# A change to a kernel

A Trainium2 kernel in Tile. Each change is traced through the code before it is run; then its result is given, and at the end why.

## The inputs

From the reference program:

~~~python
D_MODEL = 1024
BATCH = 1
SEQ = 512
DEPTH = 2
N_EVEN = (DEPTH + 1) // 2
N_ODD = DEPTH // 2
RMS_EPS = 1e-6
MLA_HEADS = 8
MLA_NOPE = 64
MLA_ROPE = 32
MLA_V = 64
Q_LORA = 384
KV_LORA = 256
ROPE_BASE = 10000.0
Q_BLOCK = 128
MLA_OUT = MLA_HEADS * MLA_V
MLA_COLS = Q_LORA + KV_LORA + MLA_ROPE
RWKV_HEAD = 64
RWKV_DIM = D_MODEL // 2
RWKV_HEADS = RWKV_DIM // RWKV_HEAD
DECAY_LORA = 64
AAA_LORA = 64
GATE_LORA = 128
RWKV_GN_EPS = RWKV_HEAD * 1e-5
RWKV_COLS = 3 * RWKV_DIM + DECAY_LORA + AAA_LORA + GATE_LORA
IN_EVEN = MLA_COLS + RWKV_COLS
MIX_EVEN = MLA_OUT + RWKV_DIM
HG_K = 128
HG_HEADS = D_MODEL // HG_K
HG_V = D_MODEL // HG_HEADS
HG_QK_DIM = HG_HEADS * HG_K
HG_V_DIM = HG_HEADS * HG_V
HG_CHUNK = 32
IN_ODD = 2 * HG_QK_DIM + 2 * HG_V_DIM
FFN_HIDDEN = -(-8 * D_MODEL // (3 * 256)) * 256
kernel_name = 'hybrid_mla_rwkv7_hgrn2_adaln'
_first_inputs = setup_inputs
~~~

The reference program's inputs, by name, type and shape:

~~~text
x: float32 [1, 512, 1024]
c: float32 [1, 1024]
positions: int32 [1, 512]
ada_w: float32 [2, 1024, 6144]
ada_b: float32 [2, 6144]
norm_mix: float32 [2, 1024]
norm_ffn: float32 [2, 1024]
w_in_even: float32 [1, 1024, 2464]
mla_q_norm: float32 [1, 384]
mla_w_uq: float32 [1, 384, 768]
mla_kv_norm: float32 [1, 256]
mla_w_ukv: float32 [1, 256, 1024]
rwkv_mu: float32 [1, 1792]
rwkv_w0: float32 [1, 512]
rwkv_w2: float32 [1, 64, 512]
rwkv_a0: float32 [1, 512]
rwkv_a2: float32 [1, 64, 512]
rwkv_g2: float32 [1, 128, 512]
rwkv_k_k: float32 [1, 512]
rwkv_k_a: float32 [1, 512]
rwkv_r_k: float32 [1, 8, 64]
rwkv_ln_w: float32 [1, 512]
rwkv_ln_b: float32 [1, 512]
w_out_even: float32 [1, 1024, 1024]
w_in_odd: float32 [1, 1024, 4096]
hg_lb_logits: float32 [2, 1024]
hg_out_norm: float32 [1, 128]
w_out_odd: float32 [1, 1024, 1024]
ffn_w_gate: float32 [2, 1024, 2816]
ffn_w_up: float32 [2, 1024, 2816]
ffn_w_down: float32 [2, 2816, 1024]
final_norm: float32 [1024]
~~~

## The kernel

This version passes the check below. Parts that the changes do not touch are left out, as marked.

~~~python
from contextlib import ExitStack
from itertools import cycle
import numpy as np
import concourse.bass as bass
import concourse.tile as tile
from concourse import mybir
F32 = mybir.dt.float32
F32R = mybir.dt.float32r
I32 = mybir.dt.int32
NX = 2
MJ, MK = 2, 1
HEAD_OUT = (1, 2, 2, 3)
ADA_A = [1, 2, 1, 0]
ADA_H = [1, 3, 2, 2, 5, 2, 1, 4]
BF16 = mybir.dt.bfloat16
U8 = mybir.dt.uint8
AF = mybir.ActivationFunctionType
ALU = mybir.AluOpType
AX = mybir.AxisListType
PSUM = bass.MemoryType.PSUM
P = 128
T = 512
D = 1024
KT = 8
NB = 4
HID = 2816
HT = 22
C_DEC = float(np.exp(-0.5))
EPS = 1e-6
SCALE = 96.0 ** -0.5
NEG = -1.0e30
TWO_PI = 6.283185307179586
PI2_A = 6.28125
MAGIC = 12582912.0
def _cut(v, bits):
    m, e = np.frexp(v)
    return float(np.ldexp(np.floor(m * 2.0 ** bits), e - bits))
PI2_B = _cut(TWO_PI - PI2_A, 11)
PI2_C = float(np.float32(TWO_PI - PI2_A - PI2_B))
INV_FREQ = np.array([
    1.0, 0.5623413324356079, 0.3162277638912201, 0.17782793939113617, 0.10000000149011612,
    0.05623412877321243, 0.03162277862429619, 0.017782794311642647, 0.009999999776482582,
    0.005623413249850273, 0.003162277862429619, 0.0017782794311642647, 0.0010000000474974513,
    0.000562341301701963, 0.0003162277862429619, 0.00017782794020604342], np.float32)
class Cols:
    def __init__(self):
        self.at, self.n = {}, 0
    def add(self, name, n):
        self.at[name] = (self.n, n)
        self.n += n
PRM = Cols()
for _n, _k in (("ada_b", 96), ("norm_mix", 16), ("norm_ffn", 16), ("final_norm", 8),
               ("q_norm", 3), ("kv_norm", 2), ("mu", 14), ("w0", 4), ("a0", 4), ("k_k", 4),
               ("k_a", 4), ("r_k", 4), ("ln_b", 4), ("ln_w", 4), ("lb", 16), ("out_norm", 1)):
    PRM.add(_n, _k)
CST = Cols()
for _n, _k in (("ident", 128), ("cent", 128), ("BB", 128), ("B2", 2), ("invf", 1), ("phase", 1)):
    CST.add(_n, _k)
MSK = Cols()
for _n, _k in (("rw", 256), ("hg", 80), ("diag", 32)):
    MSK.add(_n, _k)
def _const_arrays():
    c = np.zeros((P, CST.n), np.float32)
    m = np.zeros((P, MSK.n), np.float32)
    i = np.arange(P)
    def put(a, cols, name, v):
        o, n = cols.at[name]
        a[:, o:o + n] = v
    put(c, CST, "ident", np.eye(P))
    causal = np.where(np.arange(T)[None] <= i[:, None] + 3 * P, 0.0, NEG).astype(np.float32)
    put(c, CST, "BB", i[:, None] // 64 == i[None] // 64)
    put(c, CST, "cent", np.eye(P) - (i[:, None] // 64 == i[None] // 64) / 64.0)
    e = (i[:64, None] % 32 == i[None] % 32).astype(np.float32)
    put(c, CST, "B2", np.stack([i < 64, i >= 64], 1))
    f = np.concatenate([INV_FREQ, INV_FREQ, -INV_FREQ, INV_FREQ])
    put(c, CST, "invf", np.concatenate([f, f])[:, None])
    ph = np.concatenate([np.full(32, np.pi / 2), np.zeros(32)])
    put(c, CST, "phase", np.concatenate([ph, ph])[:, None])
    s, t = i[:, None] % 64, i[None] % 64
    even = np.where(i[None] < 64, s <= t, s < t)
    odd = np.where(i[None] < 64, s < t, s <= t)
    put(m, MSK, "rw", np.concatenate([even, odd], 1))
    s = i[:, None]
    lv = []
    s, j = s % 32, np.arange(32)
    for b in (1, 2, 4, 8, 16):
        tr = j[(j // b) % 2 == 1][None]
        lv.append((s // b + 1 == tr // b) & ((s // b) % 2 == 0))
    put(m, MSK, "hg", np.concatenate(lv, 1))
    put(m, MSK, "diag", s == j[None])
    return c, m, e, causal
def _build(tc, I, out, dbg=None):
    nc = tc.nc
    with ExitStack() as ctx:
        _body(ctx, tc, nc, I, out, dbg or {})
def _body(ctx, tc, nc, I, out, dbg):
    V, S_, G, TE = nc.vector, nc.scalar, nc.gpsimd, nc.tensor
    cnt = [0]
    def nm(s):
        cnt[0] += 1
        return f"{s}_{cnt[0]}"
    def pools(stack, *specs, space=None):
        def make(bufs, n=T, dt=F32):
            tag = nm("p")
            kw = {"space": space} if space else {}
            pool = stack.enter_context(tc.tile_pool(name=tag, bufs=bufs, **kw))
            return lambda d=None: pool.tile([P, n], d or dt, tag=tag, name=nm("t"))
        return [make(*sp) if isinstance(sp, tuple) else make(sp) for sp in specs]
    cp = ctx.enter_context(tc.tile_pool(name="cp", bufs=1))
    WR, WH, WL = pools(ctx, (2, 1024), (2, 1024, F32R), (2, 1024, F32R))
    tp = ctx.enter_context(tc.tile_pool(name="tp", bufs=8))
    X_, = pools(ctx, 8)
    TB = {1: 4, 2: 4, 4: 8, 8: 6}
    def t_(n, dt=F32, own=""):
        return tp.tile([P, n], dt, tag=f"t{n}{own}", name=nm("t"), bufs=4 if own else TB[n])
    def dump(name, ap):
        if name in dbg:
            nc.sync.dma_start(out=dbg[name], in_=ap)
    def load(pool, name, n, dt=F32):
        t = pool.tile([P, n], dt, name="c_" + name)
        nc.sync.dma_start(out=t, in_=I[name])
        return t
    cond = cp.tile([P, D], F32, name="cond")
    nc.sync.dma_start(out=cond[0:1], in_=I["c"])
    xT = [X_() for _ in range(KT)]
    for k in range(KT):
        nc.sync.dma_start(out=xT[k], in_=I["xT"][k])
    prm = load(cp, "prm", PRM.n)
    cst = cp.tile([P, CST.n], F32, name="cst")
    nc.sync.dma_start(out=cst[:, :P], in_=I["cst"][:, :P])
    ones, means = cp.tile([P, 1], F32, name="ones"), cp.tile([P, 2], F32, name="means")
# ... lines 132 to 134 left out
    msk = cp.tile([P, MSK.n], U8, name="msk")
    def pr(name, j=0, n=1):
        o, _ = PRM.at[name]
        return prm[:, o + j:o + j + n]
    def cs_(name):
        o, n = CST.at[name]
        return cst[:, o:o + n]
    def mk(name, j=0, n=None):
        o, w = MSK.at[name]
        return msk[:, o + j:o + j + (n or w)]
    ident = cs_("ident")
    blk = lambda b: slice(b * P, (b + 1) * P)
    c4 = lambda t: t.rearrange("p (c t) -> p c t", c=4)
    c8 = lambda t: t.rearrange("p (c t) -> p c t", c=8)
    def split(raw, hi, lo, n=T):
        S_.copy(hi[:, :n], raw[:, :n])
        V.tensor_tensor(out=lo[:, :n], in0=raw[:, :n], in1=hi[:, :n].bitcast(F32), op=ALU.subtract)
    wsets, wnext = [(WR, WH, WL)], [0]
    def wload(ap, n, keep=False):
        wnext[0] += 1
        R, H, L = wsets[wnext[0] % len(wsets)]
        raw = R()
        nc.sync.dma_start(out=raw[:, :n], in_=ap)
        hi, lo = H(), L()
        split(raw, hi, lo, n)
        return (hi, lo, raw) if keep else (hi, lo)
    def mm3(ps, w, offs, xs, first=True, last=True):
        n = len(offs)
        hi, lo = w
        for q, o in enumerate(offs):
            xh, xl = xs[q]
            a, b = hi[:, o:o + P], lo[:, o:o + P]
            TE.matmul(ps, a, xh, start=first and q == 0, stop=False)
            TE.matmul(ps, b, xh, start=False, stop=False)
            TE.matmul(ps, a, xl, start=False, stop=last and q == n - 1)
    OFF = [k * P for k in range(KT)]
    early = []
    def dense(PA, ap, xs):
        w = early.pop(0) if early else wload(ap, len(xs) * P)
        ps = PA()
        mm3(ps, w, OFF[:len(xs)], xs)
        return ps
    def rsqrt(src, n, mul, add, cap=None, own=""):
        v = t_(n, own=own)
        V.tensor_scalar(out=v, in0=src, scalar1=mul, scalar2=add, op0=ALU.mult, op1=ALU.add)
        y = t_(n, I32, own)
        V.tensor_scalar(out=y, in0=v.bitcast(I32), scalar1=-0.5, scalar2=float(0x5F3759DF), op0=ALU.mult, op1=ALU.add)
        y = y.bitcast(F32)
        a = t_(n, own=own)
        V.scalar_tensor_tensor(out=a, in0=y, scalar=-0.5, in1=y, op0=ALU.mult, op1=ALU.mult)
        V.tensor_tensor(out=a, in0=a, in1=v, op=ALU.mult)
        z = t_(n, own=own)
        V.scalar_tensor_tensor(out=z, in0=a, scalar=1.5, in1=y, op0=ALU.add, op1=ALU.mult)
        V.tensor_tensor(out=a, in0=z, in1=z, op=ALU.mult)
        V.tensor_tensor(out=a, in0=a, in1=v, op=ALU.mult)
        V.scalar_tensor_tensor(out=v, in0=a, scalar=-10.0 / 3.0, in1=a, op0=ALU.add, op1=ALU.mult)
        V.tensor_scalar(out=v, in0=v, scalar1=0.375, scalar2=1.875, op0=ALU.mult, op1=ALU.add)
        y = t_(n, own=own)
        V.tensor_tensor(out=y, in0=z, in1=v, op=ALU.mult)
# ... lines 194 to 196 left out
    def transpose4(ps, src):
        for b in range(NB):
            TE.transpose(ps[:, blk(b)], src[:, blk(b)], ident)
    class Stats:
        def __init__(self, n, alloc):
            self.n, self.alloc, self.acc, self.last = n, alloc, None, None
        def close(self):
            V.tensor_tensor(out=self.acc, in0=self.acc, in1=self.last, op=ALU.add)
            self.last = None
        def add(self, x):
            if self.acc is None:
                self.acc = self.last
            elif self.last is not None:
                V.tensor_tensor(out=self.acc, in0=self.acc, in1=self.last, op=ALU.add)
            self.last = self.alloc()
            S_.activation(self.last, x, AF.Square)
        def end(self, PB):
            ps = PB()
            ts = [t for t in (self.acc, self.last) if t is not None]
            for t in ts:
                for b in range(NB):
                    TE.matmul(ps[:, b:b + 1], t[:, blk(b)], ones, start=t is ts[0] and b == 0,
                              stop=t is ts[-1] and b == NB - 1)
            return rsqrt(ps[:, :NB], NB, 1.0 / self.n, EPS)
    def token_bc(y, PB):
        ps = PB()
        for b in range(NB):
            TE.matmul(ps[:, blk(b)], y[:, b:b + 1].to_broadcast([P, P]), ident, start=b == 0, stop=b == NB - 1)
        return ps
    S_.activation(cond[0:1], cond[0:1], AF.Silu)
    half_b = cp.tile([P, 96], F32, name="half_b")
    V.tensor_single_scalar(out=half_b, in_=pr("ada_b", 0, 96), scalar=0.5, op=ALU.mult)
    mods = [cp.tile([P, 48], F32, name=f"mod{l}") for l in range(2)]
    gA = [[cp.tile([P, KT], F32, name=f"gA{l}{s}") for s in range(2)] for l in range(2)]
    def ada(l, j, alloc):
# ... lines 232 to 241 left out
        if q == 1:
            S_.activation(mod, a[:, 0:1], AF.Identity, bias=pr("ada_b", i))
        else:
            S_.activation(a, a, AF.Identity, bias=half_b[:, i:i + 1], accum_out=mod)
        for s, name, o in ((0, "norm_mix", 8), (1, "norm_ffn", 32)):
# ... lines 247 to 249 left out
    def mod_tile(l, s, k, rb, M_, H_):
        sh = 24 * s + k
        u = M_()
        V.scalar_tensor_tensor(out=u, in0=xT[k], scalar=gA[l][s][:, k:k + 1], in1=rb, op0=ALU.mult, op1=ALU.mult)
        b = mods[l][:, sh:sh + 1]
        hi, lo = H_(), H_()
        S_.activation(hi, u, AF.Identity, bias=b)
        V.scalar_tensor_tensor(out=lo, in0=u, scalar=b, in1=hi.bitcast(F32), op0=ALU.add, op1=ALU.subtract)
        return hi, lo
    def norm_h(l, s, y, M_, H_, PB):
        rb = token_bc(y, PB)
        return [mod_tile(l, s, k, rb, M_, H_) for k in range(KT)]
    def residual(ps, k, gate, stats):
        V.scalar_tensor_tensor(out=xT[k], in0=ps, scalar=gate, in1=xT[k], op0=ALU.mult, op1=ALU.add)
        if stats:
            stats.add(xT[k])
    def ahead(l, s, ap, nxt, xg, ps, bp, rb):
        hi, lo, raw = wload(ap, D, keep=True)
        for k in range(KT):
            mm3(ps, (hi, lo), [k * P], [xg[k]], first=k == 0, last=k == KT - 1)
# ... lines 270 to 272 left out
        b = t_(1, own="b")
        S_.copy(b, bp[:, 0:1])
        early.extend(wload(n, D) for n in nxt)
        def end():
            w = WR()
            t, rbs = w[:, :T], w[:, T:]
            S_.copy(rbs, rb)
            V.tensor_tensor(out=t, in0=ps, in1=rbs, op=ALU.mult)
            return t, b, rbs
        return end
    def scaled(l, s, k, alloc):
        g = gA[l][s][:, k:k + 1]
        hi, lo = alloc(), alloc()
        S_.activation(hi, xT[k], AF.Copy, scale=g)
        V.scalar_tensor_tensor(out=lo, in0=xT[k], scalar=g, in1=hi.bitcast(F32), op0=ALU.mult, op1=ALU.subtract)
        return hi, lo
    def ffn(l, rb, first, extra=(), nxt=None):
        with ExitStack() as st:
            M_, A_, AD = pools(st, 8, (22, T, F32R), (2, 1024))
            PA = lambda: next(banks)()
            todo = list(extra)
            due = [0.0]
            def more(n):
                due[0] += n
                while todo and due[0] >= 1:
                    due[0] -= 1
                    ada(*todo.pop(0), AD)
# ... lines 300 to 304 left out
            for half in range(2):
                acts = []
                for j in range(half * nh, half * nh + nh):
                    sg = M_()
                    if j == 0:
                        S_.activation(sg, first[0], AF.Silu, bias=first[1])
                    else:
                        S_.activation(sg, dense(PA, I[f"fg{l}"][j], hs), AF.Silu)
                    V.tensor_tensor(out=sg, in0=dense(PA, I[f"fu{l}"][j], hs), in1=sg, op=ALU.mult)
                    hi, lo = A_(), A_()
                    split(sg, hi, lo)
                    acts.append((hi, lo))
                    more(MJ)
                for k in range(KT):
# ... lines 319 to 323 left out
                    if half and nxt is not None:
                        xg.append(scaled(l + 1, 0, k, H_))
                    more(MK)
            rb = token_bc(stats.end(PB), PB)
            return rb, ahead(l + 1, 0, nxt[0], nxt[1:], xg, PA(), PB(), rb) if nxt is not None else None
    later = iter(range(16, 40))
    def gates(n, alloc):
        for _ in range(n):
            ada(0, next(later), alloc)
    with ExitStack() as l0:
        AB, RP, M_ = pools(l0, (1, 8 * 1024), 21, 20)
        HR = lambda: M_(F32R)
        lp = l0.enter_context(tc.tile_pool(name="lp", bufs=1))
        yh = [None] * KT
        pairs = [None] * 4
        e_all = lp.tile([P, 32], F32, name="e_all")
        bv = [lp.tile([P, T], F32, name=f"bv{p}") for p in range(4)]
        causal = lp.tile([P, T], BF16, name="causal")
        trig = lp.tile([P, T], F32, name="trig")
        onesr = trig[0:1, :P]
        V.memset(onesr, 1.0)
        with ExitStack() as st:
            PC, = pools(st, 2, space=PSUM)
            for q in range(2):
                ps, cq = PC(), cond[:, q * T:(q + 1) * T]
                TE.matmul(ps, onesr, cq[0:1], start=True, stop=True)
                (V.tensor_copy if q else S_.copy)(cq, ps)
        A_all = AB()
        A5 = A_all.rearrange("p (e g w q f) -> p e g w q f", e=2, g=4, w=2, q=4)
        A4 = [A5[:, :, c // 2, c % 2] for c in range(8)]
        chunk = lambda t, c: t[c // 4][:, (c // 2 % 2) * 256 + (c % 2) * P:(c // 2 % 2) * 256 + (c % 2) * P + P]
        SCA, = pools(l0, (1, 1024))
        with ExitStack() as ph:
            RT, = pools(ph, 9)
            pp = ph.enter_context(tc.tile_pool(name="pp", bufs=1))
            omu = pp.tile([P, 14], F32, name="omu")
            V.tensor_scalar(out=omu, in0=pr("mu", 0, 14), scalar1=-1.0, scalar2=1.0, op0=ALU.mult, op1=ALU.add)
            oka = pp.tile([P, 4], F32, name="oka")
            V.tensor_scalar(out=oka, in0=pr("k_a", 0, 4), scalar1=-1.0, scalar2=1.0, op0=ALU.mult, op1=ALU.add)
            G.memset(A_all, 0.0)
            rst = pp.tile([P, T], F32, name="rst")
            G.memset(rst, 1.0)
            G.memset(c8(rst)[:, :, 0:1], 0.0)
            def shifted(j, ps, alloc):
                o = alloc()
                S_.activation(o, ps, AF.Copy, scale=omu[:, j:j + 1])
                V.scalar_tensor_tensor(out=o[:, 1:], in0=ps[:, :T - 1], scalar=pr("mu", j), in1=o[:, 1:],
                                       op0=ALU.mult, op1=ALU.add)
                return o
            hs = []
            with ExitStack() as st:
                PA, PP = pools(st, 6, 2, space=PSUM)
# ... lines 376 to 381 left out
                for k in range(KT):
                    ada(0, 8 + k, RP)
                    ada(0, k, RP)
                    hs.append(mod_tile(0, 0, k, rb, M_, HR))
                    w = wload(I["win0a"][k], 768)
                    for j in range(6):
                        mm3(ps6[j], w, [j * P], [hs[k]], first=k == 0, last=k == KT - 1)
                pre = {j: shifted(j, ps6[j], RT if j == 0 else RP if j in (1, 4) else X_) for j in (5, 4, 0, 2, 3, 1)}
            PS, PT, PO = pools(l0, 2, 1, 1, space=PSUM)
            PP, PA1, PA2 = pools(ph, 1, 1, 2, space=PSUM)
            banks = cycle((PA2, PA2, PA1))
            PA = lambda: next(banks)()
# ... lines 394 to 404 left out
            def rw_prep(p, d, wa):
                k, r, v = d["k"], d["r"], d["v"]
                zw = PT()
                TE.matmul(zw, w2a2[0:64, blk(p)], wa[0:64], start=True, stop=True)
                sw = RT()
                S_.activation(sw, zw, AF.Sigmoid, bias=pr("w0", p))
                za = PO()
                TE.matmul(za, w2a2[64:128, blk(p)], wa[64:128], start=True, stop=True)
                a = RT()
                S_.activation(a, za, AF.Sigmoid, bias=pr("a0", p))
# ... lines 415 to 440 left out
                k2 = cs
                V.tensor_scalar(out=k2, in0=a, scalar1=pr("k_a", p), scalar2=oka[:, p:p + 1],
                                op0=ALU.mult, op1=ALU.add)
                V.tensor_tensor(out=k2, in0=k2, in1=k, op=ALU.mult)
                rk = k
                V.scalar_tensor_tensor(out=rk, in0=r, scalar=pr("r_k", p), in1=k2, op0=ALU.mult, op1=ALU.mult)
                yield
                bp = PP()
                TE.matmul(bp, cs_("BB"), rk, start=True, stop=True)
                V.tensor_tensor(out=bv[p], in0=bp, in1=v, op=ALU.mult)
                S_.activation(bv[p], bv[p], AF.Identity, bias=pr("ln_b", p))
                ar, bk = [RP(), RP()], [RP(), RP()]
                g2v = lambda t, q: t[:, 256 * q:256 * q + 256].rearrange("p (g t) -> p g t", g=2)
                g4v = lambda t, q: t[:, 256 * q:256 * q + 256].rearrange("p (g w t) -> p g w t", g=2, w=2)
                inner = lambda t: t.rearrange("p (g x) -> p g x", g=2)[:, :, 64:192]
                inner4 = lambda t: t.rearrange("p (g w t) -> p g w t", g=2, w=4)[:, :, 1:3, :]
                outer = lambda t: t.rearrange("p (g w t) -> p g w t", g=2, w=4)[:, :, 0:4:3, :]
                for q in range(2):
                    V.tensor_tensor(out=inner(ar[q])[:, :, 1:], in0=g2v(kk, q)[:, :, 1:],
                                    in1=g2v(pw, q)[:, :, :P - 1], op=ALU.mult)
                    V.tensor_tensor(out=inner4(ar[q])[:, :, :, 0:1], in0=g4v(kk, q)[:, :, :, 0:1],
                                    in1=pm[:, 4 * q:4 * q + 4].rearrange("p (g w) -> p g w", g=2).unsqueeze(3),
                                    op=ALU.mult)
                    V.tensor_tensor(out=outer(ar[q]), in0=g4v(r, q), in1=g4v(pw, q), op=ALU.mult)
                V.scalar_tensor_tensor(out=kk, in0=kk, scalar=-1.0, in1=a, op0=ALU.mult, op1=ALU.mult)
                for q in range(2):
                    V.tensor_tensor(out=inner(bk[q]), in0=g2v(kk, q), in1=g2v(pi, q), op=ALU.mult)
                    V.tensor_tensor(out=outer(bk[q]), in0=g4v(k2, q), in1=g4v(pi, q), op=ALU.mult)
                pairs[p] = dict(ar=ar, bk=bk, v=v)
            sc = SCA()
            sc5 = sc.rearrange("p (j g h) -> p g h j", j=32, g=4)
            def a_mats(p):
                for hp in range(2):
                    rows = slice(64 * hp, 64 * hp + 64)
                    for w in range(2):
                        ps = (PT, PO)[w]()
                        for g in range(4):
                            c = 2 * g + w
                            TE.matmul(ps[:, blk(g)], chunk(pairs[p]["bk"], c)[rows], chunk(pairs[p]["ar"], c)[rows],
                                      start=g == 0, stop=g == 3)
                        dst = A5[:, hp, :, w, p]
                        V.copy_predicated(dst, mk("rw", P * w, P).unsqueeze(1).to_broadcast([P, 4, P]), c4(ps))
                        o = 64 - 64 * w
                        for b in range(2):
                            rr = slice(o + 32 * b, o + 32 * b + 32)
                            S_.copy(sc5[rr, :, 4 * hp + p], dst[rr, :, o + 32 * b:o + 32 * b + 32])
            proj = lambda j, alloc: pre[j] if j < 6 else shifted(j, dense(PA, I["win0"][j - 6], hs), alloc)
            wa = proj(0, RT)
            S_.activation(wa[0:64], wa[0:64], AF.Tanh)
            todo = iter(())
            for p in range(4):
                d = {}
                d["k"] = proj(2 + 3 * p, X_)
                next(todo, None)
                d["r"] = proj(3 + 3 * p, X_)
                for _ in todo:
                    pass
                if p:
                    a_mats(p - 1)
                d["v"] = proj(4 + 3 * p, RP)
                if p == 0:
                    sg = proj(1, RP)
                    S_.activation(sg, sg, AF.Sigmoid)
                todo = rw_prep(p, d, wa)
                next(todo)
                gates(ADA_A[p], RP)
            for _ in todo:
                pass
            a_mats(3)
        with ExitStack() as ph:
            RM, = pools(ph, 4)
            Rm = []
            with ExitStack() as st:
                SC, GS = pools(st, (2, 1024), (2, 256))
                tmp_, = pools(st, (2, 1024))
                PG, = pools(st, 2, space=PSUM)
                u, f = SC(), SC()
                V.transpose(u, sc)
                G.memset(f, 0.0)
                G.memset(f[:, 0:1024:33], 1.0)
                def at(t, row, col, *dims):
                    return bass.AP(tensor=t.tensor, offset=t.offset + 32 * row + col,
                                   ap=[list(t.ap[0])] + [list(d) for d in dims])
                for s in range(15):
                    n, m = 15 - s, s + 1
                    d = tmp_()[:, :2 * n * m].rearrange("p (b t m) -> p b t m", b=2, t=n)
                    V.tensor_tensor(out=d, in0=at(u, s + 1, s, (528, 2), (32, n), (0, m)),
                                    in1=at(f, s, 0, (528, 2), (0, n), (1, m)), op=ALU.mult)
                    rows = at(f, s + 1, 0, (528, 2), (32, n), (1, m))
                    V.tensor_tensor(out=rows, in0=rows, in1=d, op=ALU.add)
                y = tmp_()[:, :256].rearrange("p (t m) -> p t m", t=16)
                for m in range(0, 16, 4):
                    n = 16 - m
                    d = tmp_()[:, :64 * n].rearrange("p (t m s) -> p t m s", t=16, m=4)
                    V.tensor_tensor(out=d, in0=at(u, 16, m, (32, 16), (0, 4), (1, n)),
                                    in1=at(f, m, m, (0, 16), (1, 4), (32, n)), op=ALU.mult)
                    V.tensor_reduce(out=y[:, :, m:m + 4], in_=d, axis=AX.X, op=ALU.add)
                ya = y[:, 0:1, 0:1]
                for t in range(0, 16, 4):
                    n = t + 4
                    d = tmp_()[:, :64 * n].rearrange("p (t m s) -> p t m s", t=4, m=16)
                    V.tensor_tensor(out=d, in0=at(f, 16 + t, 16, (32, 4), (0, 16), (1, n)),
                                    in1=at(ya, 0, 0, (0, 4), (1, 16), (16, n)), op=ALU.mult)
                    V.tensor_reduce(out=at(f, 16 + t, 0, (32, 4), (1, 16)), in_=d, axis=AX.X, op=ALU.add)
                rc, tn = SCA(), SC()
                V.transpose(tn, f.rearrange("p (t m) -> p m t", t=32))
                V.transpose(rc, f)
                blocks = lambda t, g: t.rearrange("p (j g h) -> p g h j", j=32, g=4)[:, g]
                for g in range(4):
                    gp = PG()
                    for w in range(2):
                        o = 64 - 64 * w
                        for h in range(8):
                            TE.matmul(gp[o + 32:o + 64, h * 32:h * 32 + 32],
                                      A4[2 * g + w][o:o + 32, h // 4, h % 4, o + 32:o + 64],
                                      blocks(tn, g)[o:o + 32, h], start=True, stop=True,
                                      tile_position=(o, o + 32))
                    gs = GS()
                    for o in (0, 64):
                        S_.copy(gs[o + 32:o + 64], gp[o + 32:o + 64, :256])
                    wp_ = PG()
                    for o in (0, 64):
                        for h in range(8):
                            TE.matmul(wp_[o:o + 32, h * 32:h * 32 + 32], gs[o + 32:o + 64, h * 32:h * 32 + 32],
                                      blocks(rc, g)[o + 32:o + 64, h], start=True, stop=True,
                                      tile_position=(o + 32, o))
                    r = RM()
                    G.memset(r, 0.0)
                    r3 = r.rearrange("p (h t) -> p h t", h=8)
                    for o in (0, 64):
                        S_.copy(r3[o:o + 32, :, 0:32], blocks(rc, g)[o:o + 32])
                        S_.copy(r3[o + 32:o + 64, :, 32:64], blocks(rc, g)[o + 32:o + 64])
                        V.tensor_copy(r3[o:o + 32, :, 32:64],
                                      wp_[o:o + 32, :256].rearrange("p (h t) -> p h t", h=8))
                    Rm.append(r3)
            with ExitStack() as st:
                XS, YS, YN, UV, BN, SN = pools(st, 1, 2, 1, 3, 2, (2, 256))
                PX, PU, PT_ = pools(st, 2, 1, 1, space=PSUM)
                sb = SCA()
                G.memset(sb, 0.0)
                sbd = [sb[:, 512 * i:512 * i + 512] for i in range(2)]
                bd = lambda t, q: t.rearrange("p (q v) -> p q v", q=4)[64 * q:64 * q + 64, :, 64 * q:64 * q + 64]
                for p in range(4):
                    yh[4 + p] = (RP(F32R), RP(F32R))
                def natural(g):
                    ps = PT_()
                    for p in range(4):
                        TE.matmul(ps[:, blk(p)], pairs[p]["v"][:, blk(g)], cs_("cent"), start=p == 0, stop=p == 3)
                    ev, od = UV(), UV()
                    S_.copy(ev[0:64], ps[0:64])
                    S_.copy(od[64:128], ps[64:128])
                    G.memset(ev[64:128], 0.0)
                    G.memset(od[0:64], 0.0)
                    return ev, od
                h64 = lambda h: slice(64 * h, 64 * h + 64)
                e3 = e_all.rearrange("p (q c) -> p q c", q=4)
                state = [None]
                def chain(c, uv, bn):
                    w = c % 2
                    o, yo = (0, 64) if w else (64, 0)
                    orow = slice(o, o + 64)
                    ps = PX()
                    if c:
                        for p in range(4):
                            TE.matmul(ps[:, blk(p)], chunk(pairs[p]["ar"], c), sbd[c % 2][:, blk(p)],
                                      start=p == 0, stop=False)
                    for h in range(8):
                        TE.matmul(ps[orow, h64(h)], A4[c][:, h % 2, h // 2, orow], uv[:, h64(h)],
                                  start=c == 0 and h == 0, stop=h == 7, tile_position=(0, o))
                    xs = XS()
                    S_.copy(xs[orow], ps[orow])
                    ups = PU()
                    for h in range(8):
                        TE.matmul(ups[orow, h64(h)], Rm[c // 2][orow, (h % 2) * 4 + h // 2], xs[orow, h64(h)],
                                  start=h == 0, stop=h == 7, tile_position=(o, o))
                    V.tensor_copy(uv[orow], ups[orow])
                    if c < 7:
                        sps = PU()
                        for h in range(8):
                            TE.matmul(sps[64 * (h % 2):64 * (h % 2) + 64, h64(h // 2)], bn[:, h64(h)], uv[:, h64(h)],
                                      start=h < 2, stop=h >= 6, tile_position=(0, 64 * (h % 2)))
                        ec = e3[:, :, c:c + 1].to_broadcast([P, 4, 64])
                        q4 = lambda t: t.rearrange("p (q v) -> p q v", q=4)
                        new = sbd[(c + 1) % 2]
                        t = sps[:, :256]
# ... lines 626 to 628 left out
                        for q in range(2):
                            rows = slice(64 * q, 64 * q + 64)
                            V.tensor_tensor(out=bd(new, q), in0=q4(t)[rows], in1=ec[rows], op=ALU.mult)
                        if c < 6:
                            state[0] = SN()
                            V.tensor_tensor(out=q4(state[0]), in0=q4(t), in1=ec, op=ALU.mult)
                    return ps, yo
                def finish(c, uv, xy, yo, ys):
                    yrow = slice(yo, yo + 64)
                    for h in range(8):
                        TE.matmul(xy[yrow, h64(h)], A4[c][:, h % 2, h // 2, yrow], uv[:, h64(h)],
                                  start=c == 0 and h == 0, stop=h == 7, tile_position=(0, yo))
                    S_.copy(ys[yrow], xy[yrow])
                def group_norm(g, ys):
                    b8 = lambda t: t.unsqueeze(2).to_broadcast([P, 8, 64])
                    sq = YN()
                    S_.activation(sq, ys, AF.Square)
                    var = t_(8)
                    V.tensor_reduce(out=var, in_=c8(sq), axis=AX.X, op=ALU.add)
                    rs = rsqrt(var, 8, 1.0 / 64, 64e-5)
                    V.tensor_tensor(out=c8(ys), in0=c8(ys), in1=b8(rs), op=ALU.mult)
                    ps = PT_()
                    transpose4(ps, ys)
# ... lines 652 to 659 left out
                    for p in range(4):
                        hi, lo = yh[4 + p]
                        S_.copy(hi[:, blk(g)], yf[:, blk(p)])
                        V.tensor_tensor(out=lo[:, blk(g)], in0=yf[:, blk(p)], in1=hi[:, blk(g)].bitcast(F32),
                                        op=ALU.subtract)
                def keys(c):
                    ps = PT_()
                    for p in range(4):
                        TE.transpose(ps[:, blk(p)], chunk(pairs[p]["bk"], c), ident)
                    bn = BN()
                    S_.copy(bn, ps)
                    return bn
                nat = {}
                bns = {}
                done = None
                for c in range(8):
# ... lines 676 to 678 left out
                    uv = nat[c // 2][c % 2]
                    bn = keys(c) if c < 7 else None
                    xy, yo = chain(c, uv, bn)
                    if done:
# ... lines 683 to 691 left out
        V.tensor_scalar(out=ang, in0=ang, scalar1=cs_("invf"), scalar2=None, op0=ALU.mult)
        n = pos.bitcast(F32)
        def reduce(turn, consts):
            V.tensor_scalar(out=n, in0=ang, scalar1=1.0 / turn, scalar2=MAGIC, op0=ALU.mult, op1=ALU.add)
            V.tensor_scalar(out=n, in0=n, scalar1=-MAGIC, scalar2=None, op0=ALU.add)
            for c in consts:
                V.scalar_tensor_tensor(out=ang, in0=n, scalar=-c, in1=ang, op0=ALU.mult, op1=ALU.add)
        reduce(TWO_PI * 4096.0, [c * 4096.0 for c in (PI2_A, PI2_B, PI2_C)])
        reduce(TWO_PI, (PI2_A, PI2_B, PI2_C))
        V.tensor_scalar(out=ang, in0=ang, scalar1=cs_("phase"), scalar2=None, op0=ALU.add)
        reduce(TWO_PI, (TWO_PI,))
        V.tensor_scalar(out=ang, in0=ang, scalar1=3.1415925, scalar2=-3.1415925, op0=ALU.min, op1=ALU.max)
# ... lines 704 to 706 left out
        sums = PO()
        for j in range(5):
            ps = dense(PS, I["winl"][j], hs)
            gain = pr("kv_norm", j) if j < 2 else pr("q_norm", j - 2)
            hi, lo = (HR(), HR()) if j < 2 else (X_(F32R), X_(F32R))
            S_.activation(hi, ps, AF.Copy, scale=gain)
            V.scalar_tensor_tensor(out=lo, in0=ps, scalar=gain, in1=hi.bitcast(F32), op0=ALU.mult, op1=ALU.subtract)
            lat.append((hi, lo))
            sq = X_()
            S_.activation(sq, ps, AF.Square)
            if j in (0, 2):
                acc = sq
            else:
                V.tensor_tensor(out=acc, in0=acc, in1=sq, op=ALU.add)
            if j in (1, 4):
# ... lines 722 to 726 left out
        ps = dense(PS, I["winl"][5], hs)
        kr = M_()
        S_.copy(kr[0:64], ps[0:64])
        rkq = lp.tile([P, 12], F32, name="rkq")
        rs = rsqrt(sums[:, :8], 8, 1.0, EPS, own="l")
        V.tensor_copy(rkq[:, :8], rs)
        V.tensor_single_scalar(out=rkq[:, 8:12], in_=rs[:, 4:8], scalar=-SCALE, op=ALU.mult)
        V.tensor_tensor(out=kr[0:64], in0=kr[0:64], in1=trig[0:64], op=ALU.mult)
        kr4, em = PS(), M_()
        nc.sync.dma_start(out=em[0:64, :P], in_=I["E"])
        TE.matmul(kr4, em[0:64, :P], kr[0:64], start=True, stop=True)
        kT = [M_(), M_()]
        for q in range(2):
            rope = slice(64, 128) if q == 0 else slice(0, 64)
            S_.copy(kT[q][rope], kr4[rope])
        wv = wload(I["wv"], 1024)
        vn = [M_() for _ in range(NB)]
        for b in range(NB):
            ps = PS()
            for k in range(2):
                (ch, cl), cols = ckv[k], slice(k * T, (k + 1) * T)
                TE.matmul(ps, ch[:, blk(b)], wv[0][:, cols], start=k == 0, stop=False)
                TE.matmul(ps, ch[:, blk(b)], wv[1][:, cols], start=False, stop=False)
                TE.matmul(ps, cl[:, blk(b)], wv[0][:, cols], start=False, stop=k == 1)
            S_.activation(vn[b], ps, AF.Copy, scale=rkq[:, b:b + 1])
        rbk = M_()
        V.tensor_copy(c4(rbk), rkq[:, 0:4].unsqueeze(2).to_broadcast([P, NB, P]))
        ps = PO()
        transpose4(ps, rbk)
        S_.copy(rbk, ps)
        halves = [(slice(64 * q, 64 * q + 64), slice(64 - 64 * q, 128 - 64 * q)) for q in range(2)]
        mla = {}
        o_pairs = []
        def scores(h, i):
            par = h % 2
            nope, rope = halves[par]
            if i == 0 and par == 0:
# ... lines 764 to 766 left out
                for q in range(2):
                    V.tensor_tensor(out=kT[q][halves[q][0]], in0=kps[halves[q][0]], in1=rbk[halves[q][0]], op=ALU.mult)
                o_pairs.append(X_())
            if i == 0:
                qps = PS()
                mm3(qps, mla["w"], [par * 384 + k * P for k in range(3)], cq)
                qt = M_()
                S_.copy(qt[nope], qps[nope])
                V.tensor_tensor(out=qt[rope], in0=qps[rope], in1=trig[rope], op=ALU.mult)
                mla["q"], mla["sum", h] = qt, t_(4)
            nk = (i + 1) * P
            sps = PS()
            TE.matmul(sps[:, :nk], mla["q"][:, blk(i)], kT[par][:, :nk], start=True, stop=True)
            mn = t_(1)
            V.tensor_tensor_reduce(out=sps[:, :nk], in0=sps[:, :nk], in1=causal[:, 3 * P - i * P:], scale=rkq[:, 8 + i:9 + i],
# ... lines 782 to 786 left out
        def values(h, i, pt):
# ... lines 788 to 794 left out
            pT = M_()
            S_.copy(pT[:, :nk], tps[:, :nk])
            for j in range(i + 1):
                TE.matmul(ops[:, i * 64:(i + 1) * 64], pT[:, blk(j)], vn[j][:, h * 64:(h + 1) * 64],
                          start=j == 0, stop=j == i)
            if i == NB - 1:
                rc = t_(4)
                V.reciprocal(rc, mla["sum", h])
                V.tensor_tensor(out=o_pairs[h // 2].rearrange("p (b w v) -> p b w v", b=NB, w=2)[:, :, h % 2, :],
                                in0=ops[:, :256].rearrange("p (b v) -> p b v", b=NB),
                                in1=rc.unsqueeze(2).to_broadcast([P, NB, 64]), op=ALU.mult)
                if h % 2:
                    ps = PT()
                    transpose4(ps, o_pairs[h // 2])
                    hi, lo = HR(), HR()
                    S_.copy(hi, ps)
                    V.tensor_tensor(out=lo, in0=ps, in1=hi.bitcast(F32), op=ALU.subtract)
                    yh[h // 2] = (hi, lo)
                if h < 4:
                    gates(ADA_H[h], WR)
        PR, = pools(l0, 4, space=PSUM)
        xs = []
        def out_rwkv(n):
            for _ in range(n):
                k = len(xs)
                x = RP()
                nc.sync.dma_start(out=x, in_=I["xT"][k])
                ps = dense(PR, I["wo0"][k, :, T:], yh[4:])
                V.scalar_tensor_tensor(out=x, in0=ps, scalar=mods[0][:, 16 + k:17 + k], in1=x,
                                       op0=ALU.mult, op1=ALU.add)
                xs.append(x)
        before = None
        for h in range(8):
# ... lines 828 to 838 left out
        for k in range(KT):
# ... lines 840 to 843 left out
            stats.add(xT[k])
            xg.append(scaled(0, 1, k, HR if k < 6 else lambda: RP(F32R)))
        rb = token_bc(stats.end(PO), PO)
        first = ahead(0, 1, I["fg0"][0], [], xg, PR(), PT(), rb)()
    for k in range(KT):
        dump(f"x1_{k}", xT[k])
    wsets.append(pools(ctx, (2, 1024), (2, 1024, F32R), (2, 1024, F32R)))
    H_, = pools(ctx, (16, T, F32R))
    PA, PB, PC, PD = pools(ctx, 3, 2, 2, 1, space=PSUM)
    banks = cycle((PA, PC, PA, PC, PA, PD))
    rb, first = ffn(0, first[2], lambda: first, [(0, j) for j in range(40, 48)] + [(1, j) for j in range(48)],
                    [I["win1"][j] for j in range(1 + NX)])
    with ExitStack() as l1:
        M_, R_, C_, Z_, N_, D_, O_ = pools(l1, 8, 10, 8, (4, 256), (2, P), (2, P), (16, T, F32R))
        lp = l1.enter_context(tc.tile_pool(name="lp1", bufs=1))
        lb, olb = lp.tile([P, 8], F32, name="lb"), lp.tile([P, 8], F32, name="olb")
        l0_, l1_ = pr("lb", 0, 8), pr("lb", 8, 8)
        mx, e0, e1 = t_(8), t_(8), t_(8)
        V.tensor_tensor(out=mx, in0=l0_, in1=l1_, op=ALU.max)
        V.tensor_tensor(out=e0, in0=l0_, in1=mx, op=ALU.subtract)
        V.tensor_tensor(out=e1, in0=l1_, in1=mx, op=ALU.subtract)
        S_.activation(e0, e0, AF.Exp)
        S_.activation(e1, e1, AF.Exp)
        V.tensor_tensor(out=mx, in0=e0, in1=e1, op=ALU.add)
        V.reciprocal(mx, mx)
        V.tensor_tensor(out=e0, in0=e0, in1=mx, op=ALU.mult)
        V.tensor_tensor(out=e1, in0=e1, in1=mx, op=ALU.mult)
        V.tensor_tensor(out=e1, in0=e0, in1=e1, op=ALU.add)
        V.tensor_tensor(out=lb, in0=e1, in1=e0, op=ALU.subtract)
        V.tensor_scalar(out=olb, in0=lb, scalar1=-1.0, scalar2=1.0, op0=ALU.mult, op1=ALU.add)
# ... lines 874 to 876 left out
        def hg_head(h):
            w1 = lambda j: I["win1"][4 * h + j]
            f = R_()
            if h == 0:
                S_.activation(f, first[0], AF.Sigmoid, bias=first[1])
            else:
                S_.activation(f, dense(PA, w1(0), hs), AF.Sigmoid)
            V.tensor_scalar(out=f, in0=f, scalar1=olb[:, h:h + 1], scalar2=lb[:, h:h + 1],
# ... lines 885 to 889 left out
            vt = R_()
            S_.copy(vt, dense(PA, w1(2), hs))
            gt = R_()
            S_.activation(gt, dense(PA, w1(3), hs), AF.Silu)
            return h, f, kk, q, vt, gt
        def hg_mix(h, f, kk, q, vt, gt):
            at, ad = C_(), D_()
            G.memset(at, 0.0)
            G.memset(ad, 0.0)
            dps = PB()
            for c in range(NB):
                for w in range(0, P, 32):
                    sl = slice(c * P + w, c * P + w + 32)
                    TE.matmul(dps[w:w + 32, c * 32:c * 32 + 32], kk[:, sl], q[:, sl], start=True, stop=True,
                              tile_position=(0, w))
            V.copy_predicated(c4(ad), mk("diag").unsqueeze(1).to_broadcast([P, NB, 32]), c4(dps[:, :P]))
            V.tensor_tensor(out=q, in0=q, in1=f, op=ALU.mult)
            vn_ = C_()
            ps = PC()
            transpose4(ps, vt)
            S_.copy(vn_, ps)
            tot, nt = f, T
            for lv in range(7):
                b = 1 << lv
                half = lambda t, w: t.rearrange("p (n w b) -> p n w b", w=2, b=b)[:, :, w, :]
                lps = PB()
                if b < 32:
                    for c in range(NB):
                        for w in range(0, P, 32):
                            sl = slice(c * P + w, c * P + w + 32)
                            TE.matmul(lps[w:w + 32, c * 16:c * 16 + 16], kk[:, sl], half(q[:, sl], 1),
                                      start=True, stop=True, tile_position=(0, w))
                    V.copy_predicated(ad.rearrange("p (c n w b) -> p c n w b", c=4, w=2, b=b)[:, :, :, 1, :],
                                      mk("hg", 16 * lv, 16).rearrange("p (n b) -> p n b", b=b)
                                      .unsqueeze(1).to_broadcast([P, NB, 16 // b, b]),
                                      lps[:, :64].rearrange("p (c n b) -> p c n b", c=4, b=b))
                    if b == 16:
                        for w in range(0, P, 32):
                            S_.copy(c4(at)[w:w + 32, :, w:w + 32], c4(ad)[w:w + 32])
                else:
                    for w in range(0, P, 2 * b):
                        for c in range(NB):
                            o = c * P + w
                            TE.matmul(lps[w:w + b, c * b:(c + 1) * b], kk[:, o:o + b], q[:, o + b:o + 2 * b],
                                      start=True, stop=True, tile_position=(0, w))
                        S_.copy(c4(at)[w:w + b, :, w + b:w + 2 * b],
                                lps[w:w + b, :4 * b].rearrange("p (c t) -> p c t", c=4))
                n2 = nt // 2
                tv = tot[:, :nt].rearrange("p (n w) -> p n w", w=2)
                bc = lambda w: tv[:, :, w:w + 1].to_broadcast([P, n2, b])
                V.tensor_tensor(out=half(q, 1), in0=half(q, 1), in1=bc(0), op=ALU.mult)
                V.tensor_tensor(out=half(kk, 0), in0=half(kk, 0), in1=bc(1), op=ALU.mult)
# ... lines 942 to 946 left out
            transpose4(ps, kk)
            S_.copy(kn, ps)
            ops = PD()
            S = None
            for c in range(NB):
                sl = blk(c)
                TE.matmul(ops[:, sl], at[:, sl], vn_[:, sl], start=True, stop=c == 0)
                if c:
                    TE.matmul(ops[:, sl], q[:, sl], S, start=False, stop=True)
                if c < NB - 1:
# ... lines 957 to 964 left out
                    S = n
# ... lines 966 to 989 left out
    with ExitStack() as st:
        M_, = pools(st, 12)
# ... lines 992 to 995 left out
def _tiles(w, cols=None):
    k, n = w.shape
    return w.reshape(k // P, P, n // P, P).transpose(2, 1, 0, 3).reshape(n // P, P, k)
# ... lines 999 to 1022 left out
        rr = [r, r[:, swap]]
# ... lines 1024 to 1048 left out
def kernel(**inputs):
# ... lines 1050 to 1053 left out
    I = {k: nc.dram_tensor(f"in_{k}", v.shape, mybir.dt.from_np(v.dtype), kind="ExternalInput").ap()
         for k, v in arrays.items()}
    out = nc.dram_tensor("out_0", (KT, P, T), F32, kind="ExternalOutput").ap()
# ... lines 1057 to 1062 left out
~~~

## The check

Each version is built for the chip and then run in the instruction-level simulator with its race detector on. The run must end, and the outputs must be finite and agree with the reference within bounds. A version can fail by a data race, a semaphore race, a deadlock, NaN or inf, wrong values, a read of memory that it has not written, or a refusal by the build. The simulator fills memory that was never written with NaN and refuses most reads of bytes that still belong to an earlier tile. Tile gives a tile its slot at its first write; tiles of one tag take their slots in the order in which the code first writes them, while other ready work may be reordered; a deadlock over slots is found when the kernel is built.

## Change 1, to the kernel above

~~~diff
--- before.py
+++ after.py
@@ -77,8 +77,11 @@
     ph = np.concatenate([np.full(32, np.pi / 2), np.zeros(32)])
     put(c, CST, "phase", np.concatenate([ph, ph])[:, None])
     s, t = i[:, None] % 64, i[None] % 64
-    even = np.where(i[None] < 64, s <= t, s < t)
-    odd = np.where(i[None] < 64, s < t, s <= t)
+    far = (s < t) & (s // 16 != t // 16)
+    low = np.where(i[:, None] < 64, s < t, far)
+    even = np.where(i[None] < 64, s <= t, low)
+    low = np.where(i[:, None] < 64, far, s < t)
+    odd = np.where(i[None] < 64, low, s <= t)
     put(m, MSK, "rw", np.concatenate([even, odd], 1))
     s = i[:, None]
     lv = []
@@ -483,7 +486,7 @@
                         o = 64 - 64 * w
                         for b in range(2):
                             rr = slice(o + 32 * b, o + 32 * b + 32)
-                            S_.copy(sc5[rr, :, 4 * hp + p], dst[rr, :, o + 32 * b:o + 32 * b + 32])
+                            S_.copy(sc5[rr, :, 4 * hp + p], c4(ps)[rr, :, o + 32 * b:o + 32 * b + 32])
             proj = lambda j, alloc: pre[j] if j < 6 else shifted(j, dense(PA, I["win0"][j - 6], hs), alloc)
             wa = proj(0, RT)
             S_.activation(wa[0:64], wa[0:64], AF.Tanh)
@@ -511,9 +514,9 @@
             RM, = pools(ph, 4)
             Rm = []
             with ExitStack() as st:
-                SC, GS = pools(st, (2, 1024), (2, 256))
-                tmp_, = pools(st, (2, 1024))
-                PG, = pools(st, 2, space=PSUM)
+                SC, XI = pools(st, (2, 1024), 4)
+                tmp_, = pools(st, (2, P))
+                PG, = pools(st, 4, space=PSUM)
                 u, f = SC(), SC()
                 V.transpose(u, sc)
                 G.memset(f, 0.0)
@@ -528,51 +531,47 @@
                                     in1=at(f, s, 0, (528, 2), (0, n), (1, m)), op=ALU.mult)
                     rows = at(f, s + 1, 0, (528, 2), (32, n), (1, m))
                     V.tensor_tensor(out=rows, in0=rows, in1=d, op=ALU.add)
-                y = tmp_()[:, :256].rearrange("p (t m) -> p t m", t=16)
-                for m in range(0, 16, 4):
-                    n = 16 - m
-                    d = tmp_()[:, :64 * n].rearrange("p (t m s) -> p t m s", t=16, m=4)
-                    V.tensor_tensor(out=d, in0=at(u, 16, m, (32, 16), (0, 4), (1, n)),
-                                    in1=at(f, m, m, (0, 16), (1, 4), (32, n)), op=ALU.mult)
-                    V.tensor_reduce(out=y[:, :, m:m + 4], in_=d, axis=AX.X, op=ALU.add)
-                ya = y[:, 0:1, 0:1]
-                for t in range(0, 16, 4):
-                    n = t + 4
-                    d = tmp_()[:, :64 * n].rearrange("p (t m s) -> p t m s", t=4, m=16)
-                    V.tensor_tensor(out=d, in0=at(f, 16 + t, 16, (32, 4), (0, 16), (1, n)),
-                                    in1=at(ya, 0, 0, (0, 4), (1, 16), (16, n)), op=ALU.mult)
-                    V.tensor_reduce(out=at(f, 16 + t, 0, (32, 4), (1, 16)), in_=d, axis=AX.X, op=ALU.add)
                 rc, tn = SCA(), SC()
                 V.transpose(tn, f.rearrange("p (t m) -> p m t", t=32))
                 V.transpose(rc, f)
                 blocks = lambda t, g: t.rearrange("p (j g h) -> p g h j", j=32, g=4)[:, g]
+                h64 = lambda h: slice(64 * h, 64 * h + 64)
+                rs, es = [], []
                 for g in range(4):
-                    gp = PG()
-                    for w in range(2):
-                        o = 64 - 64 * w
-                        for h in range(8):
-                            TE.matmul(gp[o + 32:o + 64, h * 32:h * 32 + 32],
-                                      A4[2 * g + w][o:o + 32, h // 4, h % 4, o + 32:o + 64],
-                                      blocks(tn, g)[o:o + 32, h], start=True, stop=True,
-                                      tile_position=(o, o + 32))
-                    gs = GS()
-                    for o in (0, 64):
-                        S_.copy(gs[o + 32:o + 64], gp[o + 32:o + 64, :256])
-                    wp_ = PG()
-                    for o in (0, 64):
-                        for h in range(8):
-                            TE.matmul(wp_[o:o + 32, h * 32:h * 32 + 32], gs[o + 32:o + 64, h * 32:h * 32 + 32],
-                                      blocks(rc, g)[o + 32:o + 64, h], start=True, stop=True,
-                                      tile_position=(o + 32, o))
                     r = RM()
                     G.memset(r, 0.0)
                     r3 = r.rearrange("p (h t) -> p h t", h=8)
                     for o in (0, 64):
                         S_.copy(r3[o:o + 32, :, 0:32], blocks(rc, g)[o:o + 32])
                         S_.copy(r3[o + 32:o + 64, :, 32:64], blocks(rc, g)[o + 32:o + 64])
-                        V.tensor_copy(r3[o:o + 32, :, 32:64],
-                                      wp_[o:o + 32, :256].rearrange("p (h t) -> p h t", h=8))
+                    rs.append(r)
                     Rm.append(r3)
+                    if g % 2 == 0:
+                        eb = [PG(), PG()]
+                    for h in range(8):
+                        for b in range(2):
+                            for o in (0, 64):
+                                rows = slice(o + 32 * b, o + 32 * b + 32)
+                                TE.matmul(eb[b][o:o + 64, 256 * (g % 2) + 32 * h:256 * (g % 2) + 32 * h + 32],
+                                          A4[2 * g + 1 - o // 64][rows, h // 4, h % 4, o:o + 64],
+                                          blocks(tn, g)[rows, h], start=True, stop=True,
+                                          tile_position=(o + 32 * b, o))
+                    if g % 2:
+                        es.append(SC())
+                        for b in range(2):
+                            S_.copy(es[-1].rearrange("p (x b j) -> p x b j", b=2, j=32)[:, :, b],
+                                    eb[b].rearrange("p (x j) -> p x j", j=32))
+                for g in range(4):
+                    e, x, r = es[g // 2], rs[g], rs[g]
+                    for i in range(3):
+                        xp = PG()
+                        for h in range(8):
+                            for o in (0, 64):
+                                TE.matmul(xp[o:o + 64, h64(h)], e[o:o + 64, 512 * (g % 2) + 64 * h:512 * (g % 2) + 64 * h + 64],
+                                          x[o:o + 64, h64(h)],
+                                          start=True, stop=True, tile_position=(o, o))
+                        x = XI() if i < 2 else r
+                        V.tensor_tensor(out=x, in0=xp, in1=r, op=ALU.add)
             with ExitStack() as st:
                 XS, YS, YN, UV, BN, SN = pools(st, 1, 2, 1, 3, 2, (2, 256))
                 PX, PU, PT_ = pools(st, 2, 1, 1, space=PSUM)
~~~

### Trace

1. The hunks, in order.
- Hunk 1: in mask `rw`, the strict-triangle quadrant on rows o..o+63 keeps only `far` entries (different 16-blocks).
- Hunk 2: `sc5` is copied from PSUM `c4(ps)` (PT or PO), unmasked, instead of from `dst`.
- Hunk 3: `GS` goes, `XI` (4 x [128,512]) comes, `tmp_` shrinks to 128 columns, `PG` goes from 2 to 4 banks.
- Hunk 4: the `y` loops, `gp`, `gs`, `wp_` and the off-diagonal copy into `r3` go. New: matmuls into `eb[0..1]`, copies into `es` (tag SC), three rounds of `xp` matmuls and adds, the last writing `r`.

2. Mask. For `even` (w=0), columns 64..127 take `low`: rows below 64 keep `s < t`, rows 64..127 take `far`. In `a_mats`, `o = 64 - 64 * w` is 64, so the thinned quadrant is [o:o+64, o:o+64]. For `odd` (w=1, o=0), columns 0..63 with rows below 64 take `far`. The two agree.

3. Do later readers need the dropped entries? `chain` reads `A4[c][:, h % 2, h // 2, orow]` over all 128 rows against `uv`, with o=0 for odd c and 64 for even c. Rows orow of `uv` are still zero then: `G.memset(ev[64:128], 0.0)` and `G.memset(od[0:64], 0.0)`. They are filled only afterwards by `V.tensor_copy(uv[orow], ups[orow])`. `finish` reads the yrow columns, whose mask `s <= t` is unchanged. The quadrant contributes zero either way.

4. The unmasked `sc`. Write N[s,t] for the quadrant. After `V.transpose(u, sc)`, partition (g,h) of quadrant q holds u[t*32+s'] = N[s',t]: the free index is j*32+(g,h) before, and the 32x32 block j swaps partition s' with (g,h). The kept loop reads `at(u, s + 1, s, (528, 2), (32, n), (0, m))`: rows s+1..15, column s, and with step 528 = 16*32+16 rows 17+s..31, column 16+s. At s=0: rows 1..15, column 0. At s=14: row 15, column 14, and row 31, column 30. Every read has t > s' inside one 16-block, where the old mask passed the value unchanged. The unmasked entries are finite products and are never read arithmetically.

5. The PSUM read in hunk 2. `ps[:, blk(g)]` is written on all 128 partitions by four matmuls with disjoint columns, so rows rr are written. `V.copy_predicated` and `S_.copy` now both read one bank. The Trainium skill, "PSUM — Partial Sum Buffer", states that ScalarE and VectorE reads of one bank x quadrant collide when they overlap. Both accesses are to the one tile `ps`, and Tile serialises two engines on one bank within a tile. The next PT/PO tile waits for the release, which now includes the ScalarE reads.

6. `tmp_` size. `2 * n * m` with n=15-s, m=s+1: s=0 gives 30, s=7 gives 2*8*8=128, s=14 gives 30. The maximum 128 equals P.

7. The algebra. `f` holds two 16x16 inverses per 32-block, zero elsewhere, from the memset. `r` = D, the block-diagonal inverse in [s,t] layout (upper triangular), and `tn` holds D transposed. The `eb` matmul computes lhsT.T @ rhs = F[rows,:]^T · D_b^T, so eb[b][t,j] = sum over s of F[s,t]·D[j,s] = (D·F)^T[t,32b+j]. `es` interleaves as (x,b,j) with x=(g%2,h), giving columns 512*(g%2)+64h+32b+j, the slice that `xp` reads. Then xp = e^T·x = D·F·x and x ← D + D·F·x. Three rounds give the sum of (DF)^k·D for k=0..3. With four 16-blocks (DF)^4 = 0, so this is (I−N)^-1 exactly. The old code likewise added without a sign change. Indices: o=0 selects `A4[2g+1]`, o=64 selects `A4[2g]`, matching step 2; head h = 4*hp+p matches `h // 4, h % 4`.

8. PSUM space. PS 2 + PT 1 + PO 1 live from l0; `PP, PA1, PA2` closed with the earlier `ph`. With PG 4 the total is 8 banks. SBUF in this scope: XI adds 8 KiB, GS drops 2 KiB, `tmp_` drops 8 KiB to 1 KiB, a net decrease.

9. Slots. SC has 2: `u`, `f`, then `tn` takes u's slot after the s=14 read. `es[0]` takes f's slot after both transposes; `rc` needs the SCA slot of `sc`, freed after `V.transpose(u, sc)`. `es[1]` takes tn's slot, freed after the g=3 `eb` matmuls. Those need the second `eb` pair, PG slots 3 and 4, which are free. The first `xp` needs a slot freed by the `es[0]` copies, which depend only on g=0,1. XI holds two tiles per g, each released after the next round. RM has 4 for 4 tiles. No cycle forms.

10. Written before read. `eb[b]` gets partitions 0..63 and 64..127 and all 512 columns over two g, each matmul `start=True, stop=True`, so nothing accumulates. Both b halves of `es` are copied. `xp` covers both o and all h. Round i=2 reads x from XI and writes `r` in place; the round-0 read of `r` by TensorE is an earlier tracked access.

11. Row tiles sharing a bank. The same PSUM page states that row tiles may not access one bank at the same time, and that its measured collision was on one bank x quadrant, while different quadrants ran clean for engine pairs. Tile gives two matmuls queue order only. `eb[0]` receives row tile 0 on partitions 0..63 and row tile 64 on partitions 64..127, back to back. `eb[1]` receives row tiles 32 and 96 the same way. The split by b puts row tiles that share output partitions in different banks. `xp` takes (0,0) on quadrants 0,1 and (64,64) on quadrants 2,3. In each tile a given quadrant is only ever written from one row tile.

12. Across slot reuse. An `xp` takes a bank that `eb` wrote from another row tile, but only after the ScalarE copy out of it, which waited on those matmuls. Successive `xp` tiles are separated by the VectorE add.

13. Tile positions. The Trainium skill, "TensorE: Matmul & The Clock Gate", requires the row position to equal the operands' start partition and the column position the output's, at 0/32/64/96. `eb`: rows start at o+32b, output at o, position `(o + 32 * b, o)`; K=32, M=64. `xp`: K=64, M=64 at (o,o). Whether a 32x64 tile shape has further limits the Trainium skill does not say. The new add has one PSUM input, and `xp`, `r`, `x` all start at partition 0.

14. Forecast. No certain fault was found. The algebra closes by nilpotency, the dropped mask entries meet zeros, and the slots resolve. The riskiest new access is the back-to-back `eb` matmuls from two row tiles into one bank, closed by `eb[b][o:o + 64, ...]`, which keeps them on disjoint quadrants. A whole-bank conflict rule or a refusal of the 32x64 tile remains possible. The unprinted lines of `chain` and `rw_prep` are not relied on. A pass is expected.

Verdict before the run: it passes the check (chance of passing: 77 in 100).

### Result

The version passed the check. It also gave the right result on a Trainium2 chip.

## Why change 1 passed

A near version failed with a data race:

~~~text
PsumBankConflict: PSUM bank conflict (core 0): PE WRITE(t_338_1453) and the earlier PE WRITE(t_338_1453) both use PSUM bank 4, partitions 0-31, and nothing orders them: the earlier instruction is PE instruction #634 and engine PE is only synchronized with PE instructions through #623. PSUM collision: two Tensor Engine matmuls from different row tiles (stationary operands at SBUF partitions 0 and 32, tiling mode 32x64) write the same PSUM bank quadrant (partitions 0-63 and 0-63) without ordering. The PE array runs different row tiles of one tiling mode concurrently; on trn2 this is NRT error 1004 (PSUM_COLLISION) at 4 or more fp32 columns per matmul and silently wrong sums at 1-2 columns.
[cut]
~~~

From that version to this one (the hunks that bear on the fault; one other is left out):

~~~diff
--- before.py
+++ after.py
@@ -515,7 +515,7 @@
             Rm = []
             with ExitStack() as st:
-                SC, ES, XI = pools(st, (2, 1024), 2, 2)
+                SC, XI = pools(st, (2, 1024), 4)
                 tmp_, = pools(st, (2, P))
-                PG, = pools(st, 2, space=PSUM)
+                PG, = pools(st, 4, space=PSUM)
                 u, f = SC(), SC()
                 V.transpose(u, sc)
@@ -544,23 +545,32 @@
                         S_.copy(r3[o:o + 32, :, 0:32], blocks(rc, g)[o:o + 32])
                         S_.copy(r3[o + 32:o + 64, :, 32:64], blocks(rc, g)[o + 32:o + 64])
-                    ep = PG()
+                    rs.append(r)
+                    Rm.append(r3)
+                    if g % 2 == 0:
+                        eb = [PG(), PG()]
                     for h in range(8):
-                        for b in (0, 32):
+                        for b in range(2):
                             for o in (0, 64):
-                                TE.matmul(ep[o:o + 64, 64 * h + b:64 * h + b + 32],
-                                          A4[2 * g + 1 - o // 64][o + b:o + b + 32, h // 4, h % 4, o:o + 64],
-                                          blocks(tn, g)[o + b:o + b + 32, h], start=True, stop=True,
-                                          tile_position=(o + b, o))
-                    es, x = ES(), r
-                    S_.copy(es, ep)
+                                rows = slice(o + 32 * b, o + 32 * b + 32)
+                                TE.matmul(eb[b][o:o + 64, 256 * (g % 2) + 32 * h:256 * (g % 2) + 32 * h + 32],
+                                          A4[2 * g + 1 - o // 64][rows, h // 4, h % 4, o:o + 64],
+                                          blocks(tn, g)[rows, h], start=True, stop=True,
+                                          tile_position=(o + 32 * b, o))
+                    if g % 2:
+                        es.append(SC())
+                        for b in range(2):
+                            S_.copy(es[-1].rearrange("p (x b j) -> p x b j", b=2, j=32)[:, :, b],
+                                    eb[b].rearrange("p (x j) -> p x j", j=32))
+                for g in range(4):
+                    e, x, r = es[g // 2], rs[g], rs[g]
                     for i in range(3):
                         xp = PG()
                         for h in range(8):
                             for o in (0, 64):
-                                TE.matmul(xp[o:o + 64, h64(h)], es[o:o + 64, h64(h)], x[o:o + 64, h64(h)],
+                                TE.matmul(xp[o:o + 64, h64(h)], e[o:o + 64, 512 * (g % 2) + 64 * h:512 * (g % 2) + 64 * h + 64],
+                                          x[o:o + 64, h64(h)],
                                           start=True, stop=True, tile_position=(o, o))
                         x = XI() if i < 2 else r
                         V.tensor_tensor(out=x, in0=xp, in1=r, op=ALU.add)
-                    Rm.append(r3)
             with ExitStack() as st:
                 XS, YS, YN, UV, BN, SN = pools(st, 1, 2, 1, 3, 2, (2, 256))
~~~

The weakest place is the new K=32, M=64 matmul with `tile_position=(o + 32 * b, o)`. For o=0, row tiles 0 and 32 both write partitions 0..63. For o=64, row tiles 64 and 96 both write partitions 64..127. `eb = [PG(), PG()]` with output `eb[b][o:o + 64, ...]` puts each such pair in two banks. `pools(st, 4, space=PSUM)` lets both `eb` pairs be live at once.

The near version wrote both b into one tile, `ep[o:o + 64, 64 * h + b:64 * h + b + 32]`. The message names stationary operands at partitions 0 and 32, mode 32x64, and outputs on 0-63 twice. That is likely `ep` at o=0, b=0 and b=32, 32 columns each. Disjoint columns gave no protection. That version on a chip: not run.

The deciding rule is the message's: different row tiles of one tiling mode must not write one bank quadrant unordered. The Trainium skill, "PSUM — Partial Sum Buffer", reports the same collision as measured, but also quotes the vendor as barring row tiles from the whole bank. The vendor's bar is the wider, and the page reports no measurement of row tiles on different quadrants of one bank. The passing version meets only the quadrant form, since `eb[0]` holds row tiles 0 and 64 on partitions 0..63 and 64..127. Its chip run gave the right result.

The trace in hindsight. The forecast was right. Step 11 decided it: the split by b puts row tiles with shared output partitions in different banks.

Step 12 is false in "Successive `xp` tiles are separated by the VectorE add". Of 11 successive pairs, 8 are. At the 3 changes of g, round 0 reads only `es` and `rs[g]`. This is harmless, as every `xp` uses (0,0) and (64,64).

Step 3 rested on left-out lines that fill `nat`, and step 4's "finite products" rested on left-out lines of `rw_prep`. Step 14's "The unprinted lines of `chain` and `rw_prep` are not relied on" is therefore false for `rw_prep`.

The result settles that the 32x64 tile builds and that the checker allows two row tiles on different quadrants of a bank. The chip run agrees for this kernel only.

To carry over. When a change adds matmuls with `tile_position`, list row position, output partitions and PSUM tile for each, and check that no two unordered row tiles of one tiling mode write the same bank quadrant. Disjoint columns and TensorE queue order do not separate them; a PSUM tile per row tile does.
